# A change to a kernel

A Trainium2 kernel in raw Bass. Each change is traced through the code before it is run; then its result is given, and at the end why.

## The inputs

From the reference program:

~~~python
D_MODEL = 2048
BATCH = 1
SEQ = 256
DEPTH = 1
DEC_BATCH = 8
DEC_SEQ = 8
PAST_LEN = 2048
PAGE_SIZE = 128
DH = 128
H_A = 8
HKV_A = 2
H_IDX = 16
D_IDX = 64
TOPK_IDX = 256
H_B = 8
HKV_B = 2
MOBA_BLOCK = 256
MOBA_TOPK = 3
H_C = 8
DK_C = 128
DV_C = 256
N_BUCKETS = 32
MAX_DIST = 128
D_FF = 5504
CONV_W = 3
EPS = 1e-6
ROPE_BASE = 10000.0
Q_BLOCK_A = 128
Q_BLOCK_B = 16
RET_CHUNK = 128
SPLITS = (H_A * DH, HKV_A * DH, HKV_A * DH, H_IDX * D_IDX, D_IDX, H_IDX,
          H_B * DH, HKV_B * DH, HKV_B * DH,
          H_C * DK_C, H_C * DK_C, H_C * DV_C, H_C * DV_C,
          3 * D_MODEL)
N_IN = sum(SPLITS)
kernel_name = 'hybrid_dsa_moba_retention_convffn_step'
_drawn_inputs = setup_inputs
def setup_inputs(seed: int = 0) -> dict:
    key = jax.random.key(seed)
    ks = jax.random.split(key, 32)
    n_pages = PAST_LEN // PAGE_SIZE
    n_used = DEC_BATCH * n_pages
    n_pool = n_used + n_used // 4
    def nrm(k, shape, scale):
        return scale * jax.random.normal(k, shape, jnp.float32)
    return {
        'x_prompt': nrm(ks[0], (BATCH, SEQ, D_MODEL), 1.0),
        'x_sample': nrm(ks[1], (DEC_BATCH, DEC_SEQ, D_MODEL), 1.0),
        'cache_a_k': nrm(ks[2], (DEPTH, n_pool, PAGE_SIZE, HKV_A, DH), 1.0),
        'cache_a_v': nrm(ks[3], (DEPTH, n_pool, PAGE_SIZE, HKV_A, DH), 1.0),
        'cache_a_kidx': nrm(ks[4], (DEPTH, n_pool, PAGE_SIZE, D_IDX), 1.0),
        'cache_b_k': nrm(ks[5], (DEPTH, n_pool, PAGE_SIZE, HKV_B, DH), 1.0),
        'cache_b_v': nrm(ks[6], (DEPTH, n_pool, PAGE_SIZE, HKV_B, DH), 1.0),
        'state_ret': nrm(ks[7], (DEPTH, DEC_BATCH, H_C, DK_C, DV_C), 0.1),
        'state_conv': nrm(ks[8], (DEPTH, DEC_BATCH, CONV_W - 1, D_FF), 1.0),
        'page_table': jax.random.permutation(ks[9], n_pool)[:n_used].reshape(DEC_BATCH, n_pages).astype(jnp.int32),
        'rel_bias': nrm(ks[10], (N_BUCKETS, H_A + H_B), 0.1),
        'norm_mix': 1.0 + nrm(ks[11], (DEPTH, D_MODEL), 0.02),
        'w_in': nrm(ks[12], (DEPTH, D_MODEL, N_IN), D_MODEL ** -0.5),
        'ret_gn': 1.0 + nrm(ks[13], (DEPTH, H_C * DV_C), 0.02),
        'w_pa': nrm(ks[14], (DEPTH, H_A * DH, D_MODEL), (H_A * DH) ** -0.5),
        'w_pb': nrm(ks[15], (DEPTH, H_B * DH, D_MODEL), (H_B * DH) ** -0.5),
        'w_pc': nrm(ks[16], (DEPTH, H_C * DV_C, D_MODEL), (H_C * DV_C) ** -0.5),
        'w_out': nrm(ks[17], (DEPTH, D_MODEL, D_MODEL), D_MODEL ** -0.5),
        'norm_ffn': 1.0 + nrm(ks[18], (DEPTH, D_MODEL), 0.02),
        'ffn_up': nrm(ks[19], (DEPTH, D_MODEL, D_FF), D_MODEL ** -0.5),
        'ffn_gate': nrm(ks[20], (DEPTH, D_MODEL, D_FF), D_MODEL ** -0.5),
        'conv_w': nrm(ks[21], (DEPTH, CONV_W, D_FF), CONV_W ** -0.5),
        'conv_b': nrm(ks[22], (DEPTH, D_FF), 0.02),
        'ffn_down': nrm(ks[23], (DEPTH, D_FF, D_MODEL), D_FF ** -0.5),
        'norm_final': 1.0 + nrm(ks[24], (D_MODEL,), 0.02),
    }
def setup_inputs(seed=0):
    import zlib
    import numpy as np
    out = dict(_drawn_inputs(seed))
    spreads = {}
    factors = {'rel_bias': 3.631,
     'ret_gn': 7.763,
     'norm_ffn': 2.829,
     'conv_b': 5.413,
     'norm_final': 22.822,
     'cache_b_k': 3.86,
     'cache_b_v': 3.569,
     'cache_a_k': 2.745}
    for name, (base, spread) in spreads.items():
        noise = np.random.default_rng([zlib.crc32(name.encode()), seed]).standard_normal(out[name].shape)
        drawn = base * np.exp(spread * noise) if base else spread * noise
        out[name] = __import__('jax').numpy.asarray(drawn.astype(out[name].dtype))
    for name, factor in factors.items():
        out[name] = (out[name] * factor).astype(out[name].dtype)
    return out
~~~

## The kernel

This version passes the check below. Parts that the changes do not touch are left out, as marked.

~~~python
from contextlib import ExitStack
import numpy as np
import concourse.bass as bass
from concourse import mybir
ALU = mybir.AluOpType
ACT = mybir.ActivationFunctionType
F32 = mybir.dt.float32
F32R = mybir.dt.float32r
BF16 = mybir.dt.bfloat16
I32 = mybir.dt.int32
AX_X = mybir.AxisListType.X
P = 128
D = 2048
TP, NB, TS = 256, 8, 8
NS = NB * TS
T = TP + NS
KD = D // P
H, HKV, DH, GRP = 8, 2, 128, 4
HI, DI = 16, 64
PAST, PAGE = 2048, 128
NPG = PAST // PAGE
L = PAST + TS
DFF = 5504
TA = TP + 128
KF = DFF // P
EPS = 1e-6
SCALE = DH ** -0.5
RS = (DI * HI) ** -0.5
NEG = -1e30
TAKEN = -3e38
NBUCK = 32
RVEC = 512
RD0 = 255
KU = 8
SLOTS = 4
LEAD = 3
SP_LEAD = 6
NBANK = 2
O_A, O_B, O_C = 0, 8, 16
KF1 = 22
KF2 = KF - KF1
NPAIR = NB // 2
K_LOTS = 4
Y_PARTS = ((0, 4), (4, 8), (8, 11), (11, 13))
Y_POOL = (13, KD)
V_LOTS = 6
B_QA, B_KA, B_VA, B_QI, B_KI, B_QB, B_KB, B_VB = 0, 8, 10, 12, 20, 21, 29, 31
B_QC, B_KC, B_VC, B_GC, B_GA, B_GB, B_GG = 33, 41, 49, 65, 81, 97, 113
class Job:
    def __init__(self, kind, n, w, blk, src, k=KD, wk=0):
        self.kind, self.n, self.w, self.blk, self.src, self.k, self.wk = kind, n, w, blk, src, k, wk
        self.opens = n == 0 and kind in ("ki", "pc", "out", "d1", "d2")
        self.turns = 4 if kind == "ki" else 2 if self.opens else 1
        self.second = n == 1 and kind in ("pc", "out", "d1", "d2") or kind == "qi" and n == 0
class Unit:
    def __init__(self, job, at, k0, nk):
        self.job, self.at, self.k0, self.nk = job, at, k0, nk
        self.first, self.last = k0 == 0, k0 + nk == job.k
def all_jobs():
    jobs = [Job("ki", 0, "w_in", B_KI, "h")]
    jobs += [Job("qi", i, "w_in", B_QI + i, "h") for i in range(8)]
    for kind, q, k, v in (("a", B_QA, B_KA, B_VA), ("b", B_QB, B_KB, B_VB)):
        jobs += [Job(kind, 8 + i, "w_in", k + i, "h") for i in range(2)]
# ... lines 64 to 79 left out
def all_units(jobs):
    units = []
    for at, job in enumerate(jobs):
        parts = -(-job.k // KU)
        ends = [-(-job.k * i // parts) for i in range(parts + 1)]
        units.append([Unit(job, at, a, b - a) for a, b in zip(ends[:-1], ends[1:])])
    out, at = [], 0
    while at < len(jobs):
        turns = jobs[at].turns
        out += [x for some in zip(*units[at:at + turns]) for x in some]
        at += turns
    return out
JOBS = all_jobs()
UNITS = all_units(JOBS)
N_UNITS = len(UNITS)
JOB_AT = {(j.kind, j.n): i for i, j in enumerate(JOBS)}
UNIT_END = {(u.job.kind, u.job.n): i + 1 for i, u in enumerate(UNITS) if u.last}
G_END = UNIT_END["sig", 47]
S0 = 180
BEFORE = {"x": 0, "oc": 16, "oab": 32, "m": 34, "h2": 50, "y": 66}
def done(kind, n):
    return JOB_AT[kind, n] + 1
class Chain:
    def __init__(self, eng, sem):
        self.eng, self.sem, self.n = eng, sem, 0
    def __call__(self, ins):
        ins.then_inc(self.sem, 1)
        self.n += 1
        self.eng.wait_ge(self.sem, self.n)
def build(nc, a, out):
    ctx = ExitStack()
    with ctx:
        def sem(name):
            return ctx.enter_context(nc.semaphore(name))
        o_scr = nc.dram_tensor("o_scr", [32, P, T], F32).ap()
        r_scr = nc.dram_tensor("r_scr", [16, RVEC], F32).ap()
        rr_scr = nc.dram_tensor("rr_scr", [16, 16, RVEC], F32).ap()
        w_scr = nc.dram_tensor("w_scr", [HI, NS], F32).ap()
        sig_scr = nc.dram_tensor("sig_scr", [48, P, T], F32).ap()
        ps = ctx.enter_context(nc.psum_tensor("ps", [P, 8, 512], F32))
        bank = [ps[:, i, :] for i in range(8)]
        base = -(-nc.sbuf_base // 32) * 32
        slab = (nc.sbuf_usable_end - base) // 32 * 32 - 32
        ctx.enter_context(nc.sbuf_tensor("slab", [P, slab // 4], F32))
        class Region:
            def __init__(self, start, end):
                self.at, self.end = start, end
                assert base <= start and end <= base + slab, (start - base, end - base, slab)
            def __call__(self, name, shape, dt=F32):
                n = 2 if dt == BF16 else 4
                for x in shape[1:]:
                    n *= x
                t = nc.alloc_sbuf_tensor_at(name, shape, dt, offset=self.at)
                self.at += -(-n // 32) * 32
                assert self.at <= self.end, (name, self.at - base, self.end - base)
                return t
        fix = Region(base, base + 93184)
        ident = fix("ident", [P, P])
        ones = fix("ones", [P, P])
        gmix, gffn, gfin = fix("gmix", [P, KD]), fix("gffn", [P, KD]), fix("gfin", [P, KD])
        rstd = fix("rstd", [P, T])
# ... lines 141 to 143 left out
        epsc = fix("epsc", [P, 1])
# ... lines 145 to 149 left out
        R = fix.at
        def at(start, end):
            return Region(R + start, R + end)
# ... lines 153 to 246 left out
        ring_at = rg.at - R
        kpg = rg("kpg", [P, K_LOTS, 2, 4, HKV, PAGE])
        pr = rg("pr", [P, PAST])
        pT = rg("pT", [P, 2, 4, P])
        vpg = rg("vpg", [P, V_LOTS, 2, 2, 256])
        ro = at(ring_at + 32, 109376)
        oa_hi, oa_lo = ro("oa_hi", [P, 8, T], F32R), ro("oa_lo", [P, 8, T], F32R)
        misc_at = ro.at - R
        ob_hi, ob_lo = ro("ob_hi", [P, 8, T], F32R), ro("ob_lo", [P, 8, T], F32R)
        x1_at = ro.at - R
        x1 = ro("x1", [P, KD, T])
        ost = at(x1_at, x1_at + 20480)("ost", [P, 2, 8, T])
        m_hi = at(0, 20480)("m_hi", [P, KD, T], F32R)
        m_lo = at(ring_at + 32, ring_at + 20512)("m_lo", [P, KD, T], F32R)
        rq = at(109376, 114496)
        sq = rq("sq", [P, 2, T])
        sqa = rq("sqa", [P, T])
        term = rq("term", [P, T])
        y_hi = at(0, 28160)("y_hi", [P, KF1, T], F32R)
        y_lo = at(28160, 56320)("y_lo", [P, KF1, T], F32R)
        rf = at(misc_at, x1_at)
        cw = rf("cw", [P, 4, KF])
        cst = rf("cst", [P, KF, 16])
        cend = rf("cend", [P, KF, 18])
        ue = rf("ue", [P, 2, 338])
        cv = rf("cv", [P, 2, T])
        yv = rf("yv", [P, 2, T])
        yt = rf("yt", [P, 2, T])
        xg = Region(h_at, h_at + 20480)("xg", [P, KD, T])
        w_arrived = [sem(f"w_arrived{i}") for i in range(SLOTS)]
        w_hi_done, w_lo_done, w_used, bank_free = (sem(n) for n in ("w_hi_done", "w_lo_done", "w_used", "bank_free"))
        act_chain, dve_chain = sem("act_chain"), sem("dve_chain")
        x_arrived = [sem(f"x_arrived{i}") for i in range(4)]
        g_in, ident_in, r_in, idx_in, c_in, pt_in, s_in = (
            sem(n) for n in ("g_in", "ident_in", "r_in", "idx_in", "c_in", "pt_in", "s_in"))
        eps_set, rounded, split, x_sq, x_sqs, n_sum, n_root, n_rstd = (
            sem(n) for n in ("eps_set", "rounded", "split", "x_sq", "x_sqs", "n_sum", "n_root", "n_rstd"))
# ... lines 284 to 318 left out
        xg_done, y_done = sem("xg_done"), sem("y_done")
        stored, y_out, y_pool = sem("stored"), sem("y_out"), sem("y_pool")
        NPOOL = a["cache_a_k"].shape[1]
        W = {n: a[n] for n in ("w_in", "w_pa", "w_pb", "w_pc", "w_out", "ffn_up", "ffn_gate", "ffn_down")}
        X = {"h": (h_hi, h_lo), "oc": (h_hi, h_lo), "h2": (h_hi, h_lo), "oa": (oa_hi, oa_lo), "ob": (ob_hi, ob_lo),
             "m": (m_hi, m_lo), "y": (y_hi, y_lo)}
        z = (za, zb)
        def flat(x, how="p a b -> p (a b)"):
            return x.rearrange(how)
        def spread(x):
            return x.rearrange("p (g u) -> p g u", u=32)[:, :, 0:16]
        def parity(x, e):
            return x.rearrange("p (g u) -> p g u", u=32)[:, :, 8 * e:8 * e + 8]
        def by_two(x):
            return x.rearrange("p (g u) -> p g u", u=16)
        def job_bank(j):
            return j % NBANK + (4 if j in (2, 3) else 0)
        def pair_of(x):
            return (1, x) if x < NPAIR else (0, x - NPAIR)
        block = ctx.enter_context(nc.Block())
        @block.sync
        def _(sp):
            at = 0
            def transfer(v):
                x = UNITS[v]
                if v >= SLOTS:
                    sp.wait_ge(w_lo_done, v - SLOTS + 1)
                k0 = x.job.wk + x.k0
                sp.dma_start(w_raw[:, v % SLOTS, 0:x.nk * P], flat(W[x.job.w][x.job.blk][:, k0:k0 + x.nk, :]))\
                    .then_inc(w_arrived[v % SLOTS], 16)
            def dense(n):
                nonlocal at
                for _ in range(n):
                    if at + SP_LEAD < N_UNITS:
                        transfer(at + SP_LEAD)
                    at += 1
            def page_of(b, p):
                i = b * NPG + p
                return sp.value_load(pt_sb[0:1, i:i + 1], min_val=0, max_val=NPOOL - 1)
            def index_pages(i):
                c, p = i // NPAIR, i % NPAIR
                if i >= 4:
                    sp.wait_ge(ix_s, i - 3)
                for j in range(4):
                    page = page_of(p, 4 * c + j)
                    sp.dma_start(kix[0:DI, i % 4, j, :], a["cache_a_kidx"][0][bass.ds(page, 1), :, :]
                                 .rearrange("a p d -> (a p) d")).then_inc(kix_in[i % 4], 16)
            def k_pages(x, i0, i1):
                mx, p = pair_of(x)
                for i in range(i0, i1):
                    c, s, j = i // 8, i % 8 // 4, i % 4
                    lot = 4 * x + c
                    if lot >= K_LOTS and i % 8 == 0:
                        sp.wait_ge(lg_ps, lot - K_LOTS + 1)
                    page = page_of(2 * p + s, 4 * c + j)
                    sp.dma_start(kpg[:, lot % K_LOTS, s, j], a[("cache_a_k", "cache_b_k")[mx]][0][bass.ds(page, 1)]
                                 .rearrange("a p g d -> (a p) g d")).then_inc(k_in[lot % K_LOTS], 16)
            def gate_back(n):
                if n < 4:
                    sp.wait_ge(sig_out[n], 16 * 12)
                else:
                    kind, i = (("pc", "pa", "pb")[(n - 4) // 16], (n - 4) % 16)
                    sp.wait_ge(bank_free, done(kind, i))
                sp.dma_start(sg[:, n % 4, :], sig_scr[n]).then_inc(sg_in[n % 4], 16)
            def features(g):
                sp.dma_start(xT[:, 4 * g:4 * g + 4, :], a["x"][:, 4 * g:4 * g + 4, :]).then_inc(x_arrived[g], 16)
            features(0)
            transfer(0)
# ... lines 387 to 393 left out
            dense(25)
            sp.wait_ge(pt_in, 16)
            for i in range(16):
                index_pages(i)
                dense(1)
            for h in range(H):
                dense(75 + 12 * h - at - min(h, 1))
                if h == 0:
                    sp.wait_ge(pl_evac, 16)
                sp.wait_ge(c_qk, h)
                sp.wait_ge(bank_free, done("c", 6 * h + 1))
                for a0, b0 in ((0, DI), (DI, 0)):
                    sp.dma_start(zrot[a0:a0 + DI, :, :], zqk[h % 2][b0:b0 + DI, :, :]).then_inc(c_rot, 16)
            dense(78 + 12 * H - 10 - at)
            sp.wait_ge(kv_out[1], 16)
            sp.wait_ge(c_head, H - 1)
            for i in range(0, 16, 2):
                k_pages(0, i, i + 2)
                dense(1)
            dense(3)
            sp.wait_ge(c_head, H)
            sp.wait_ge(state_out[0], 16 * H // 2)
            for i in range(16, 32, 4):
                k_pages(0, i, i + 4)
                if at < S0:
                    dense(1)
            dense(S0 - at)
            while at < UNIT_END["pb", 15]:
                u, x = UNITS[at], (at - S0) // 12 + 1
                i = (at - S0) % 12
                if x < 2 * NPAIR:
                    k_pages(x, 32 * max(i - 1, 0) // 11, 32 * i // 11)
                if G_END - 2 <= at < G_END + 6 and at % 2 == G_END % 2:
                    gate_back((at - G_END) // 2 + 1)
                dense(1)
                if u.last and u.job.kind in ("pc", "pa", "pb"):
                    n = ("pc", "pa", "pb").index(u.job.kind) * 16 + u.job.n
                    if n >= 1 and n + 3 < 48:
                        gate_back(n + 3)
            dense(N_UNITS - at)
            for g, (k0, k1) in enumerate(Y_PARTS + (Y_POOL,)):
                if g < len(Y_PARTS):
                    sp.wait_ge(y_done, g + 1)
                else:
                    sp.wait_ge(y_pool, 1)
                sp.dma_start(out["y"][:, k0:k1, :], xg[:, k0:k1, :]).then_inc(y_out, 16)
            sp.wait_ge(y_out, 16 * (len(Y_PARTS) + 1))
        @block.gpsimd
        def _(pool):
            nst = [0]
            def load(dst, src, s):
                pool.dma_start(dst, src, allow_slow_non_contiguous=True).then_inc(s, 16)
            def store(dst, src, s=None):
                pool.dma_start(dst, src).then_inc(s or stored, 16)
                if s is None:
                    nst[0] += 1
            pool.wait_ge(x_arrived[2], 16)
            load(tabx[0:NBUCK, :], a["rel_bias"], r_in)
            load(onehot[:, :], a["c_onehot"], r_in)
            load(ident[:, :], a["c_ident"], ident_in)
            load(pt_sb[:, :], a["page_table"].rearrange("(o b) n -> o (b n)", o=1), pt_in)
            for dst, n in ((csel, "c_sel"), (causP, "c_causp")):
                load(dst[:, :, :], a[n], idx_in)
# ... lines 457 to 486 left out
            def load_strip(mx):
                for b in range(8):
                    load(strip[b:P:8, :, :], bass.AP(rr_scr.tensor, mx * H * 16 * RVEC + RD0 - P - b,
                                                     [[RVEC - 8, 16], [16 * RVEC, H], [1, 384]]), strip_in)
# ... lines 491 to 499 left out
            def state_of(x, h):
                return x[0][:, h:h + 1, :, :].rearrange("b o d v -> d (b o) v")
# ... lines 502 to 514 left out
            def keys_out(mx):
                pool.wait_ge(bank_free, done("ab"[mx], 7))
                store(out["kv_" + "ab"[mx]], z[mx][:, 8:12, :], kv_out[mx])
            def prompt(mx):
                for n in range(8):
                    if mx == 0 and n == 6:
                        pool.wait_ge(pl_evac, 8)
                        load_strip(1)
                    pool.wait_ge(po_evac, 8 * mx + n + 1)
                    t, hp, i = n // 4, n % 4, 8 * mx + n
                    o = (O_A, O_B)[mx] + 2 * hp
                    store(o_scr[o:o + 2, :, t * P:(t + 1) * P].rearrange("b p t -> p b t"), oP[:, i % 4, :, :], oP_out[i % 4])
# ... lines 527 to 579 left out
            load(x1[:, :, :], a["x"], x1_in)
            pool.wait_ge(w_used, UNIT_END["pb", 15])
            load(cw[:, 0:3, :], a["conv_w"], cw_in)
            load(cw[:, 3, :], a["conv_b"], cw_in)
            load(cst[:, :, :], a["state_conv"], cw_in)
            def add_squares(i, total):
                pool.wait_ge(sq_done, total + 1)
                if i == 0:
                    ins = nc.gpsimd.tensor_copy(sqa[:, :], sq[:, total % 2, :])
                else:
                    ins = nc.gpsimd.tensor_tensor(sqa[:, :], sqa[:, :], sq[:, total % 2, :], ALU.add)
                ins.then_inc(sqa_done, 1)
                pool.wait_ge(sqa_done, total + 1)
# ... lines 593 to 595 left out
            def before(f):
                if f >= 2:
                    pool.wait_ge(cv_made, f - 1)
                    pool.wait_ge(cend_done, 2 * f - 2)
                nc.gpsimd.tensor_copy(ue[:, f % 2, 258:338].rearrange("p (r t) -> p r t", t=10)[:, :, 0:2],
                                      cst[:, f, :].rearrange("p (r t) -> p r t", t=2)).then_inc(ue_pre, 1)
            before(0)
            for f in range(KF):
                if f + 1 < KF:
                    before(f + 1)
                pool.wait_ge(ue_done, 2 * f + 2)
                nc.gpsimd.tensor_copy(cend[:, f, 0:2], ue[:, f % 2, 256:258]).then_inc(cend_done, 1)
                nc.gpsimd.tensor_copy(cend[:, f, 2:18].rearrange("p (r t) -> p r t", t=2),
                                      ue[:, f % 2, 258:338].rearrange("p (r t) -> p r t", t=10)[:, :, 8:10])\
                    .then_inc(cend_done, 1)
            pool.wait_ge(cend_done, 2 * KF)
            store(out["conv_end"], cend[:, :, :])
            pool.wait_ge(n_sum, 2)
            for i in range(KD - 1):
                add_squares(i, KD + i)
            k0, k1 = Y_POOL
            pool.wait_ge(n_rstd, 3)
            pool.wait_ge(xg_done, KD)
            nc.gpsimd.tensor_tensor(xg[:, k0:k1, :], xg[:, k0:k1, :], rstd[:, :].unsqueeze(1).to_broadcast([P, k1 - k0, T]),
                                    ALU.mult).then_inc(y_pool, 1)
            pool.wait_ge(stored, 16 * nst[0])
            pool.wait_ge(kv_out[0], 16)
            pool.wait_ge(kv_out[1], 16)
            pool.wait_ge(ki_out, 16)
        @block.tensor
        def _(pe):
            mmul, turn = nc.tensor.matmul, nc.tensor.transpose
            at = 0
            last_in_bank = {}
            def dense(n):
                nonlocal at
                for _ in range(n):
                    x = UNITS[at]
                    job, q = x.job, job_bank(x.at)
                    if x.first:
                        if q in last_in_bank:
                            pe.wait_ge(bank_free, last_in_bank[q] + 1)
                        last_in_bank[q] = x.at
                    news = job.opens or job.second
                    if job.kind == "qi" and news:
                        pe.wait_ge(split, x.k0 + x.nk)
                    elif job.kind == "pc" and job.second:
                        pe.wait_ge(split, BEFORE["oc"] + x.k0 + x.nk)
                    elif job.kind in ("pa", "pb") and job.n == 0:
                        pe.wait_ge(split, BEFORE["oab"] + (1 if job.kind == "pa" else 2))
                    elif job.kind == "out" and news:
                        pe.wait_ge(split, BEFORE["m"] + x.k0 + x.nk)
                    elif job.kind == "up" and job.n == 0:
                        pe.wait_ge(split, BEFORE["h2"] + x.k0 + x.nk)
                    elif job.kind in ("d1", "d2") and news:
                        pe.wait_ge(split, BEFORE["y"] + job.wk + x.k0 + x.nk)
                    pe.wait_ge(w_lo_done, at + 1)
                    s = at % SLOTS
                    xh, xl = X[job.src]
                    for k in range(x.nk):
                        cols = slice(k * P, (k + 1) * P)
                        if job.kind == "ki":
                            pe.wait_ge(split, x.k0 + k + 1)
                        elif job.kind == "pc" and job.opens:
                            pe.wait_ge(split, BEFORE["oc"] + x.k0 + k + 1)
                        for t, (wp, xp) in enumerate(((w_hi, xh), (w_hi, xl), (w_lo, xh))):
                            mm = mmul(bank[q][:, 0:T], wp[:, s, cols], xp[:, x.k0 + k, :],
                                      start=(x.first and k == 0 and t == 0), stop=(x.last and k == x.nk - 1 and t == 2))
                    mm.then_inc(w_used, 1)
                    at += 1
            def sums(b, *src):
                for i, x in enumerate(src):
                    mm = mmul(bank[b][:, 0:T], ones[:, :], x, start=(i == 0), stop=(i == len(src) - 1))
                return mm
            pe.wait_ge(eps_set, 1)
            dense(5)
            pe.wait_ge(x_sqs, 1)
            mmul(bank[2][:, 0:T], ones[:, :], sqx[:, 0, :], start=True, stop=True).then_inc(n_sum, 1)
            dense(1)
            pe.wait_ge(r_in, 32)
            pe.wait_ge(eps_set, 2)
            mmul(bank[3][0:16, :], tabx[:, :], onehot[:, :], start=True, stop=True).then_inc(r_ps, 1)
            dense(12)
            pe.wait_ge(ident_in, 16)
# ... lines 680 to 685 left out
            pe.wait_ge(bank_free, done("qi", 7))
            pe.wait_ge(n_root, 1)
            pe.wait_ge(r_made, 1)
            for n in range(16):
# ... lines 690 to 861 left out
            def sample(x):
# ... lines 863 to 899 left out
                for two in range(3):
# ... lines 901 to 906 left out
                    if two == 1:
                        turn(bank[6][:, P:2 * P], pn[:, :], ident[:, :]).then_inc(t_ps, 1)
                    for j in (2 * two - 2, 2 * two - 1) if two else ():
                        if j % 2:
# ... lines 911 to 927 left out
                        mmul(bank[7][:, 0:P], pTn[:, :], vnd[mx][:, :], start=False, stop=True, skip_group_check=True)\
                            .then_inc(av_done, 1)
                    dense((1, 4, 1)[two])
                pe.wait_ge(on_done, x + 1)
                turn(bank[7][:, P:2 * P], pr[:, 0:P], ident[:, :]).then_inc(ot_ps, 1)
                dense(1)
            dense(S0 - at)
            pe.wait_ge(near_done, 1)
            for x in range(2 * NPAIR):
                if x == NPAIR:
                    pe.wait_ge(m16_done, 1)
                sample(x)
            assert at == S0 + 96, at
            dense(UNIT_END["up", 0] - at)
            pe.wait_ge(sqa_done, KD)
            sums(2, sqa[:, :]).then_inc(n_sum, 1)
            dense(N_UNITS - at)
            pe.wait_ge(sqa_done, 2 * KD - 1)
            pe.wait_ge(sq_done, 2 * KD)
            sums(3, sqa[:, :], sq[:, (2 * KD - 1) % 2, :]).then_inc(n_sum, 1)
        @block.scalar
        def _(act):
            A = Chain(act, act_chain)
            fn = nc.scalar.activation
            at = 0
            hi_at = 0
            def high(v):
                if v >= SLOTS:
                    act.wait_ge(w_used, v - SLOTS + 1)
                act.wait_ge(w_arrived[v % SLOTS], 16 * (v // SLOTS + 1))
                n = UNITS[v].nk * P
                fn(w_hi[:, v % SLOTS, 0:n], w_raw[:, v % SLOTS, 0:n], ACT.Copy).then_inc(w_hi_done, 1)
            def evacuated(j):
                job = JOBS[j]
                if job.kind == "sig":
                    act.wait_ge(bank_free, j + 1)
                    fn(sg[:, job.n % 4, :], sg[:, job.n % 4, :], ACT.Sigmoid).then_inc(sig_done, 1)
                elif job.kind == "pb":
                    act.wait_ge(m_done, job.n + 1)
                    fn(m_hi[:, job.n, :], m_f[:, job.n, :], ACT.Copy).then_inc(rounded, 1)
                elif job.kind == "out":
                    act.wait_ge(bank_free, j + 1)
                    if job.n == 0:
                        act.wait_ge(s_in, 80)
                    fn(h_hi[:, job.n, :], x1[:, job.n, :], ACT.Copy, scale=gffn[:, job.n:job.n + 1]).then_inc(rounded, 1)
                    squares(job.n, job.n)
                elif job.kind == "gate":
                    act.wait_ge(bank_free, j + 1)
                    fn(y_hi[:, job.n % KF1, :], yt[:, job.n % 2, :], ACT.Copy).then_inc(rounded, 1)
                elif job.kind == "d2":
                    act.wait_ge(bank_free, j + 1)
                    squares(job.n, KD + job.n)
                    fn(xg[:, job.n, :], x1[:, job.n, :], ACT.Copy, scale=gfin[:, job.n:job.n + 1]).then_inc(xg_done, 1)
            def squares(i, total):
                if total >= 2:
                    act.wait_ge(sqa_done, total - 1)
                fn(sq[:, total % 2, :], x1[:, i, :], ACT.Square).then_inc(sq_done, 1)
            def later(j):
                job = JOBS[j]
                if job.kind == "sig":
                    act.wait_ge(sig_done, job.n + 1)
                    act.dma_start(sig_scr[job.n], sg[:, job.n % 4, :]).then_inc(sig_out[job.n % 4], 16)
                elif job.kind == "up":
                    act.wait_ge(cv_made, job.n + 1)
                    if job.n >= 2:
                        act.wait_ge(split, BEFORE["y"] + job.n - 1)
                    fn(yv[:, job.n % 2, :], cv[:, job.n % 2, :], ACT.Gelu).then_inc(g_done, 1)
            def dense(n):
                nonlocal at
                for _ in range(n):
                    if at == G_END:
                        split_c()
                    if at + LEAD < N_UNITS:
                        high(at + LEAD)
                    if at >= 1 and UNITS[at - 1].last:
                        evacuated(UNITS[at - 1].at)
                    if at >= 2 and UNITS[at - 2].last:
                        later(UNITS[at - 2].at)
                    at += 1
# ... lines 1007 to 1010 left out
            for k in range(KD):
                if k % 4 == 0:
                    act.wait_ge(x_arrived[k // 4], 16)
                fn(h_hi[:, k, :], xT[:, k, :], ACT.Copy, scale=gmix[:, k:k + 1]).then_inc(rounded, 1)
                if k == 2:
                    high(0)
# ... lines 1017 to 1063 left out
            def prompt(mx, per):
# ... lines 1065 to 1075 left out
                for n in range(10):
# ... lines 1077 to 1093 left out
                    if n >= 2:
# ... lines 1095 to 1097 left out
                        if i >= 4:
                            act.wait_ge(oP_out[i % 4], 16 * (i // 4))
                        fn(flat(oP[:, i % 4, :, :]), bank[6 + m % 2][:, 0:256], ACT.Copy).then_inc(po_evac, 1)
                    dense(per)
            prompt(0, 2)
# ... lines 1103 to 1105 left out
            def retention(h):
# ... lines 1107 to 1109 left out
                fn(flat(vnP[:, :, :]), bank[5], ACT.Copy)
                fn(vnS[:, :], bank[3][:, 0:256], ACT.Copy).then_inc(c_vn, 1)
                act.wait_ge(bank_free, done("c", 6 * h + 5))
                fn(zg[i][:, :, :], zg[i][:, :, :], ACT.Silu).then_inc(c_silu, 1)
                dense(2)
                act.wait_ge(c_s, h + 1)
                fn(s_mid[:, :], bank[4][:, 0:256], ACT.Copy).then_inc(c_mid, 1)
                dense(2)
                act.wait_ge(c_o, h + 1)
# ... lines 1119 to 1123 left out
                act.wait_ge(c_sq, h + 1)
                fn(stC[:, 0, 0:3], stC[:, 0, 0:3], ACT.Sqrt, bias=epsc[:, :], scale=1.0 / 256).then_inc(c_root, 1)
                dense(7)
            dense(0)
            for h in range(H):
                retention(h)
            def split_c():
                act.wait_ge(oc_in, 16 * 4)
                for k in range(KD):
                    if k % KU == 0:
                        act.wait_ge(w_used, G_END - 1 + k // KU)
                    fn(h_hi[:, k, :], oc_f[:, k, :], ACT.Copy).then_inc(rounded, 1)
            def sample(x):
                mx, p = pair_of(x)
# ... lines 1138 to 1155 left out
                for c in (0, 2):
                    act.wait_ge(t_ps, 5 * x + c + 1)
                    act.wait_ge(v_used, 8 * x + c)
                    fn(flat(pT[:, 0, :, :]), bank[2 + c], ACT.Copy).then_inc(pT_even, 1)
                    dense(1)
                dense(4)
                act.wait_ge(ot_ps, x + 1)
                fn(od[mx][:, :, 2 * p * TS:(2 * p + 2) * TS].rearrange("p h (b q) -> p b h q", q=TS),
                   bank[7][:, P:2 * P].rearrange("p (b h q) -> p b h q", b=2, h=H), ACT.Copy).then_inc(ot_evac, 1)
                dense(1)
            dense(S0 - at)
            for x in range(2 * NPAIR):
                sample(x)
            assert at == S0 + 96, at
            dense(6)
            act.wait_ge(oab_in, 32)
            for m in range(2):
                fn((oa_hi, ob_hi)[m][:, :, :], ost[:, m, :, :], ACT.Copy).then_inc(rounded, 1)
            dense(UNIT_END["up", 0] - at)
            act.wait_ge(n_sum, 2)
            fn(rstd[:, :], bank[2][:, 0:T], ACT.Sqrt, bias=epsc[:, :], scale=1.0 / D).then_inc(n_root, 1)
            dense(N_UNITS - at)
            evacuated(len(JOBS) - 1)
            act.wait_ge(n_sum, 3)
            fn(rstd[:, :], bank[3][:, 0:T], ACT.Sqrt, bias=epsc[:, :], scale=1.0 / D).then_inc(n_root, 1)
        @block.vector
        def _(dve):
            V = Chain(dve, dve_chain)
            tt, stt, ts = nc.vector.tensor_tensor, nc.vector.scalar_tensor_tensor, nc.vector.tensor_scalar
            copy, reduce = nc.vector.tensor_copy, nc.vector.tensor_reduce
            at = 0
            behind = iter(())
            pace = 0
            def low(v):
                dve.wait_ge(w_hi_done, v + 1)
                n, s = UNITS[v].nk * P, v % SLOTS
                tt(w_lo[:, s, 0:n], w_raw[:, s, 0:n], w_hi[:, s, 0:n].bitcast(F32), ALU.subtract).then_inc(w_lo_done, 1)
            def evacuate(j, end):
                job, psum = JOBS[j], bank[job_bank(j)][:, 0:T]
                kind, n = job.kind, job.n
                dve.wait_ge(w_used, end)
                if kind == "ki":
                    dve.wait_ge(n_rstd, 1)
                    ins = tt(zki[:, :], psum, rstd[:, :], ALU.mult)
                elif kind == "qi":
# ... lines 1201 to 1245 left out
                elif kind == "up":
                    u = ue[:, n % 2, :]
                    if n == 0:
                        dve.wait_ge(n_rstd, 2)
                    else:
                        dve.wait_ge(cend_done, 2 * max(n - 1, 0))
                    tt(u[:, 2:2 + TP], psum[:, 0:TP], rstd[:, 0:TP], ALU.mult).then_inc(ue_done, 1)
                    tt(u[:, 258:338].rearrange("p (r t) -> p r t", t=10)[:, :, 2:10],
                       psum[:, TP:T].rearrange("p (r t) -> p r t", t=TS),
                       rstd[:, TP:T].rearrange("p (r t) -> p r t", t=TS), ALU.mult).then_inc(bank_free, 1)
                    dve.wait_ge(bank_free, j + 1)
                    dve.sem_inc(ue_done, 1)
# ... lines 1258 to 1296 left out
            def dense(n):
                nonlocal at
                for _ in range(n):
                    if at == G_END:
                        split_c(0, KU)
                        evacuate(UNITS[at - 1].at, at)
                        split_c(KU, KD)
                    if at + LEAD < N_UNITS:
                        low(at + LEAD)
                    if at >= 1 and UNITS[at - 1].last and at != G_END:
                        evacuate(UNITS[at - 1].at, at)
                    if at >= 2 and UNITS[at - 2].last:
                        later(UNITS[at - 2].at)
                    for _ in range(pace):
                        next(behind, None)
                    at += 1
            def take8(vals, rows, best):
                V(nc.vector.max(best[0:rows, :], vals))
                yield
                V(nc.vector.match_replace(vals, best[0:rows, :], vals, TAKEN))
                yield
            def choose():
                for t in range(2):
                    nk = (t + 1) * P
                    for _ in range(TP // 4 // 8):
                        yield from take8(accP[:, t, 0:nk], P, top8)
                    ts(sel16[:, t, 0:nk], accP[:, t, 0:nk], TAKEN, NEG, ALU.not_equal, ALU.mult).then_inc(sel_done, 1)
                    yield
                dve.wait_ge(sc_done, 5)
                for _ in range(256 // 8):
                    yield from take8(score[:, :], P, top8b)
                ts(m16[:, :], score[:, :], TAKEN, NEG, ALU.not_equal, ALU.mult).then_inc(m16_done, 1)
                yield
# ... lines 1330 to 1502 left out
            assert at == 174, at
            def split_c(k0, k1):
                for k in range(k0, k1):
                    dve.wait_ge(rounded, BEFORE["oc"] + k + 1)
                    tt(h_lo[:, k, :], oc_f[:, k, :], h_hi[:, k, :].bitcast(F32), ALU.subtract).then_inc(split, 1)
            def sample(x):
# ... lines 1509 to 1534 left out
                if mx == 1:
                    ts(bias[:, 0:8], stS[:, 3, 0:8], top[:, 9:10], None, ALU.subtract)
                    ts(bias[:, 8:9], top[:, 9:10], -1.0, None, ALU.mult).then_inc(mx_done, 1)
                else:
                    ts(bias[:, 0:1], top[:, 9:10], -1.0, None, ALU.mult).then_inc(mx_done, 1)
                dense(4)
                dve.wait_ge(ex_done, x + 1)
# ... lines 1542 to 1546 left out
                for c in (1, 3):
                    dve.wait_ge(t_ps, 5 * x + c + 1)
                    dve.wait_ge(v_used, 8 * x + (4 if c == 3 else 0))
                    copy(flat(pT[:, 1, :, :]), bank[2 + c]).then_inc(pT_odd, 1)
                    if c == 3:
# ... lines 1552 to 1557 left out
                dense(2)
            dense(S0 - at)
            for x in range(2 * NPAIR):
                sample(x)
            assert at == S0 + 96, at
            dense(6)
            for m in range(2):
                dve.wait_ge(rounded, BEFORE["oab"] + m + 1)
                tt((oa_lo, ob_lo)[m][:, :, :], ost[:, m, :, :], (oa_hi, ob_hi)[m][:, :, :].bitcast(F32), ALU.subtract)\
                    .then_inc(split, 1)
            dense(UNIT_END["up", 0] - at)
            V(nc.vector.memset(ue[:, :, 0:2], 0.0))
            dve.wait_ge(n_root, 2)
            nc.vector.reciprocal(rstd[:, :], rstd[:, :]).then_inc(n_rstd, 1)
            dve.wait_ge(cw_in, 48)
            dense(N_UNITS - at)
            evacuate(len(JOBS) - 1, N_UNITS)
            dve.wait_ge(n_root, 3)
            nc.vector.reciprocal(rstd[:, :], rstd[:, :]).then_inc(n_rstd, 1)
            dve.wait_ge(n_rstd, 3)
            dve.wait_ge(xg_done, KD)
            for k0, k1 in Y_PARTS:
                tt(xg[:, k0:k1, :], xg[:, k0:k1, :], rstd[:, :].unsqueeze(1).to_broadcast([P, k1 - k0, T]), ALU.mult)\
                    .then_inc(y_done, 1)
def constants():
    f = np.float32
    c = {"c_ident": np.eye(P, dtype=f)}
    pos = np.concatenate([np.arange(TP), np.tile(PAST + np.arange(TS), NB)]).astype(f)
    inv = f(10000.0) ** (-np.arange(0, DH, 2, dtype=f) / f(DH))
    ang = pos[None, :] * inv[:, None].astype(f)
    c["c_cos"] = np.concatenate([np.cos(ang)] * 2).astype(f)
    c["c_sin"] = np.concatenate([-np.sin(ang), np.sin(ang)]).astype(f)
    lg = np.log1p(-np.exp2(-5.0 - np.arange(H)))
    i = np.arange(P, dtype=np.float64)
    diff = i[None, :] - i[:, None]
    c["c_intrap"] = np.where(diff[:, None, :] >= 0, np.exp(np.maximum(diff, 0)[:, None, :] * lg[None, :, None]), 0).astype(f)
    r, q = np.arange(NS) // TS, np.arange(NS) % TS
    d8 = q[None, :] - q[:, None]
    ok = (r[None, :] == r[:, None]) & (d8 >= 0)
    place = 32 * (r // 2) + 8 * (r % 2) + q
    c["c_intras"] = np.zeros((P, H, P), f)
    c["c_intras"][place[:, None], :, place[None, :]] = np.where(
        ok[:, :, None], np.exp(np.maximum(d8, 0)[:, :, None] * lg[None, None, :]), 0)
    c["c_cross"] = np.broadcast_to(np.exp((i + 1)[None, :] * lg[:, None]), (P, H, P)).astype(f)
    c["c_tailp"] = np.exp((P - 1 - i)[:, None] * lg[None, :]).astype(f)
    c["c_tails"] = np.zeros((P, H, 2), f)
    c["c_tails"][place, :, r % 2] = np.exp((TS - 1 - q)[:, None] * lg[None, :])
    c["c_decay"] = np.broadcast_to(np.exp(np.array([P, TS])[:, None] * lg[None, :]), (P, 2, H)).astype(f)
    dist = RD0 - np.arange(RVEC)
    n = np.maximum(dist, 0)
    half = NBUCK // 2
    nf = np.maximum(n, 1).astype(f)
    large = half + (np.log(nf / f(half)) / f(np.log(128 / half)) * f(NBUCK - half)).astype(np.int32)
    bucket = np.where(n < half, n, np.minimum(large, NBUCK - 1))
    one = np.zeros((NBUCK + 1, RVEC), f)
    one[np.where(dist < 0, NBUCK, bucket), np.arange(RVEC)] = 1
    c["c_onehot"] = one
    k = np.arange(TP)
    qpos = np.arange(P)[:, None] + P * np.arange(2)[None, :]
    c["c_causp"] = np.where(k[None, None, :] <= qpos[:, :, None], 0, NEG).astype(f)
    srow = 32 * (2 * (r % NPAIR % 2) + r // NPAIR) + TS * (r % NPAIR) + q
    c["c_causs"] = np.zeros((P, TS), f)
    c["c_causs"][srow] = np.where(np.arange(TS)[None, :] <= q[:, None], 0, NEG)
    hq, s32 = np.arange(P) % TS, np.arange(32)
    c["c_sel"] = ((s32[None, None, :] // TS == np.arange(NB)[None, :, None] % NPAIR)
                  & (s32[None, None, :] % TS == hq[:, None, None])).astype(f)
    half_of, pair = np.arange(P) // NS, np.arange(NPAIR)
    own = 2 * pair[None, :] + half_of[:, None]
    c["c_bmask"] = np.where(own[:, :, None] == np.arange(NB)[None, None, :], 0, NEG).reshape(P, NPAIR * NB).astype(f)
    c["c_gmask"] = np.where(np.arange(P)[:, None] % NS // 32 == np.arange(HKV)[None, :], 0, NEG).astype(f)
    e = (r[:, None, None] == own.T[None, :, :]) & (q[:, None, None] == hq[None, None, :])
    c["c_ecur"] = np.zeros((P, NPAIR, P), np.uint16)
    c["c_ecur"][srow] = np.where(e, 0x3F80, 0)
    return {n: np.ascontiguousarray(v) for n, v in c.items()}
_INS = ['cache_a_v', 'cache_b_v', 'state_ret', 'page_table', 'rel_bias']
_OUTS = [("y", (P, KD, T)), ("kv_a", (P, 4, T)), ("ki", (DI, T)), ("kv_b", (P, 4, T)),
         ("ret_p", (1, 1, H, DH, 256)), ("ret_s", (1, NB, H, DH, 256)), ("conv_end", (P, KF, 18))]
def lay_in(x):
    def features(v):
        v = np.asarray(v)
        return v.reshape(v.shape[0], -1, P).transpose(2, 1, 0)
    def blocks(v):
        return features(np.asarray(v).reshape(1, -1))[:, :, 0]
    def keys_last(v):
        v = np.asarray(v)
        return v.swapaxes(2, v.ndim - 1)
    def tiles(w):
        k, n = w.shape
        return w.reshape(k // P, P, n // P, P).transpose(2, 1, 0, 3)
# ... lines 1647 to 1662 left out
    def rows(v):
        return v.transpose(2, 1, 0).reshape(v.shape[2], -1)
# ... lines 1665 to 1674 left out
def kernel(**inputs):
# ... lines 1676 to 1679 left out
    for name, x in [(n, inputs[n]) for n in _INS] + sorted(lay_in(inputs).items()) + sorted(constants().items()):
        x = np.ascontiguousarray(x)
        arrays[f"in_{name}"] = x
        a[name] = nc.dram_tensor(f"in_{name}", x.shape, mybir.dt.from_np(x.dtype), kind="ExternalInput").ap()
    for name, shape in _OUTS:
        out[name] = nc.dram_tensor(f"out_{name}", shape, F32, kind="ExternalOutput").ap()
# ... lines 1686 to 1689 left out
~~~

## The check

Each version is built for the chip and then run in the instruction-level simulator with its race detector on. The run must end, and the outputs must be finite and agree with the reference within bounds. A version can fail by a data race, a semaphore race, a deadlock, NaN or inf, wrong values, a read of memory that it has not written, or a refusal by the build. The simulator fills memory that was never written with NaN and refuses most reads of bytes that still belong to an earlier tile.

## Change 1, to the kernel above

~~~diff
--- before.py
+++ after.py
@@ -41,8 +41,9 @@
 KF2 = KF - KF1
 NPAIR = NB // 2
 K_LOTS = 4
-Y_PARTS = ((0, 4), (4, 8), (8, 11), (11, 13))
-Y_POOL = (13, KD)
+Y_PARTS = ((0, 1), (1, 2), (2, 4), (4, 6), (6, 8), (8, 10), (10, 12), (12, 14))
+Y_POOL = (14, KD)
+SUM_LOTS = ((0, P), (P, 2 * P), (T - P, T))
 V_LOTS = 6
 B_QA, B_KA, B_VA, B_QI, B_KI, B_QB, B_KB, B_VB = 0, 8, 10, 12, 20, 21, 29, 31
 B_QC, B_KC, B_VC, B_GC, B_GA, B_GB, B_GG = 33, 41, 49, 65, 81, 97, 113
@@ -262,6 +263,7 @@
         sq = rq("sq", [P, 2, T])
         sqa = rq("sqa", [P, T])
         term = rq("term", [P, T])
+        by_token = at(rq.at - R - 1280, rq.at - R - 1088)("by_token", [P, 2, 24])
         y_hi = at(0, 28160)("y_hi", [P, KF1, T], F32R)
         y_lo = at(28160, 56320)("y_lo", [P, KF1, T], F32R)
         rf = at(misc_at, x1_at)
@@ -431,11 +433,9 @@
                     if n >= 1 and n + 3 < 48:
                         gate_back(n + 3)
             dense(N_UNITS - at)
-            for g, (k0, k1) in enumerate(Y_PARTS + (Y_POOL,)):
-                if g < len(Y_PARTS):
-                    sp.wait_ge(y_done, g + 1)
-                else:
-                    sp.wait_ge(y_pool, 1)
+            for g in range(0, len(Y_PARTS), 2):
+                k0, k1 = Y_PARTS[g]
+                sp.wait_ge(y_done, g + 1)
                 sp.dma_start(out["y"][:, k0:k1, :], xg[:, k0:k1, :]).then_inc(y_out, 16)
             sp.wait_ge(y_out, 16 * (len(Y_PARTS) + 1))
         @block.gpsimd
@@ -614,7 +614,7 @@
             for i in range(KD - 1):
                 add_squares(i, KD + i)
             k0, k1 = Y_POOL
-            pool.wait_ge(n_rstd, 3)
+            pool.wait_ge(n_root, 4)
             pool.wait_ge(xg_done, KD)
             nc.gpsimd.tensor_tensor(xg[:, k0:k1, :], xg[:, k0:k1, :], rstd[:, :].unsqueeze(1).to_broadcast([P, k1 - k0, T]),
                                     ALU.mult).then_inc(y_pool, 1)
@@ -943,8 +943,19 @@
             sums(2, sqa[:, :]).then_inc(n_sum, 1)
             dense(N_UNITS - at)
             pe.wait_ge(sqa_done, 2 * KD - 1)
+            for g, (t0, t1) in enumerate(SUM_LOTS):
+                mmul(bank[3 + g][:, 0:8], sqa[:, t0:t1], ones[:, 0:8], start=True, stop=False)
             pe.wait_ge(sq_done, 2 * KD)
-            sums(3, sqa[:, :], sq[:, (2 * KD - 1) % 2, :]).then_inc(n_sum, 1)
+            for g, (t0, t1) in enumerate(SUM_LOTS):
+                mm = mmul(bank[3 + g][:, 0:8], sq[:, (2 * KD - 1) % 2, t0:t1], ones[:, 0:8], start=False, stop=True)
+            mm.then_inc(n_sum, 1)
+            pe.wait_ge(n_rstd, 3)
+            for b in (2, 6):
+                for g, (t0, t1) in enumerate(SUM_LOTS):
+                    n = T - 2 * P if g == 1 else P
+                    mm = mmul(bank[b][:, t0:t0 + n], by_token[:, 1, 8 * g:8 * g + 1].to_broadcast([P, P]), ident[:, 0:n],
+                              start=True, stop=True)
+                mm.then_inc(n_sum, 1)
         @block.scalar
         def _(act):
             A = Chain(act, act_chain)
@@ -1174,10 +1185,22 @@
             dense(UNIT_END["up", 0] - at)
             act.wait_ge(n_sum, 2)
             fn(rstd[:, :], bank[2][:, 0:T], ACT.Sqrt, bias=epsc[:, :], scale=1.0 / D).then_inc(n_root, 1)
+            dense(UNIT_END["d2", 0] - at)
+            A(fn(by_token[:, 0, 0:1], epsc[:, :], ACT.Sqrt))
             dense(N_UNITS - at)
             evacuated(len(JOBS) - 1)
             act.wait_ge(n_sum, 3)
-            fn(rstd[:, :], bank[3][:, 0:T], ACT.Sqrt, bias=epsc[:, :], scale=1.0 / D).then_inc(n_root, 1)
+            fn(by_token[:, 0, :].rearrange("p (g u) -> p g u", u=8), ps[:, 3:6, 0:8], ACT.Sqrt, bias=epsc[:, :], scale=1.0 / D).then_inc(n_root, 1)
+            act.wait_ge(n_sum, 5)
+            fn(rstd[:, :], bank[6][:, 0:T], ACT.Copy).then_inc(n_root, 1)
+            for g in range(1, len(Y_PARTS), 2):
+                k0, k1 = Y_PARTS[g]
+                act.wait_ge(y_done, g + 1)
+                act.dma_start(out["y"][:, k0:k1, :], xg[:, k0:k1, :]).then_inc(y_out, 16)
+                if g == 3:
+                    k0, k1 = Y_POOL
+                    act.wait_ge(y_pool, 1)
+                    act.dma_start(out["y"][:, k0:k1, :], xg[:, k0:k1, :]).then_inc(y_out, 16)
         @block.vector
         def _(dve):
             V = Chain(dve, dve_chain)
@@ -1573,11 +1596,11 @@
             dense(N_UNITS - at)
             evacuate(len(JOBS) - 1, N_UNITS)
             dve.wait_ge(n_root, 3)
-            nc.vector.reciprocal(rstd[:, :], rstd[:, :]).then_inc(n_rstd, 1)
-            dve.wait_ge(n_rstd, 3)
-            dve.wait_ge(xg_done, KD)
+            nc.vector.reciprocal(by_token[:, 1, :], by_token[:, 0, :]).then_inc(n_rstd, 1)
+            dve.wait_ge(n_sum, 4)
             for k0, k1 in Y_PARTS:
-                tt(xg[:, k0:k1, :], xg[:, k0:k1, :], rstd[:, :].unsqueeze(1).to_broadcast([P, k1 - k0, T]), ALU.mult)\
+                dve.wait_ge(xg_done, k1)
+                tt(xg[:, k0:k1, :], xg[:, k0:k1, :], bank[2][:, 0:T].unsqueeze(1).to_broadcast([P, k1 - k0, T]), ALU.mult)\
                     .then_inc(y_done, 1)
 def constants():
     f = np.float32
~~~

### Trace

1. Hunks in order.
 - Constants: `Y_PARTS` becomes eight parts covering 0..14, `Y_POOL` becomes (14, 16), and `SUM_LOTS` is ((0,128),(128,256),(192,320)), since T = 320.
 - SBUF: new `by_token` [P, 2, 24], F32, placed from `rq.at`.
 - SP: stores only even parts; the wait on `y_pool` leaves SP.
 - Pool: waits `n_root` 4 instead of `n_rstd` 3.
 - PE: token-major sums into banks 3, 4, 5, then a broadcast into banks 2 and 6; `n_sum` rises to 5.
 - ACT: an early Sqrt, a Sqrt over three banks, a Copy of bank 6 to `rstd`, then the odd stores and the pool store.
 - DVE: reciprocal in `by_token`, multiplies from bank 2, waits on `xg_done` per part.

2. Where does `by_token` lie? `rq = at(109376, 114496)` holds `sq` 2560, `sqa` 1280 and `term` 1280 bytes, so `rq.at - R` = 114496. `by_token` is 113216..113408, which is 192 bytes = 2*24*4. It starts exactly at `term` and leaves `sq` and `sqa` alone. The region `ro` ends at 109376 at most, so `x1` does not reach it. The start is a multiple of 32 relative to R, and the allocation fits its Region exactly.

3. Is `term` still live when ACT first writes there? That write, `A(fn(by_token[:, 0, 0:1], epsc[:, :], ACT.Sqrt))`, comes after `dense(UNIT_END["d2", 0] - at)`. The users of `term` are in left-out lines of `evacuate` or `later`. The printed FFN code works on `ue`, `cv`, `yv`, `yt`, and the printed mix code on `m_f`, so no printed line uses `term` in the down projection. Earlier DVE uses in the mix are ordered before ACT by `m_done` and later `bank_free` waits. Nothing printed shows a conflict; the unseen lines leave some risk.

4. Sums. `mmul(bank[3 + g][:, 0:8], sqa[:, t0:t1], ones[:, 0:8], start=True, stop=False)` has stationary [128 features, 128 tokens] and moving [128, 8], so partition m of the output holds the sum for token t0+m, in 8 equal columns. Each group sits in its own bank, so three open groups do not clear each other's bits. `sqa_done` 31: Pool ran `add_squares(i, KD + i)` for i = 0..14, giving 16 + 15 = 31. The last square is total 31, slot 1, which is `(2 * KD - 1) % 2`, guarded by `sq_done` 32. All 16 features are counted once.

5. Do banks 3, 4 and 5 have other users now? `job_bank` gives 0 or 1, plus 4 only for jobs 2 and 3. The last dense evacuation reads bank 0 or 1. The sample phase used banks 2..5 through `pT` copies by ACT and DVE; those precede the `rounded` and `split` increments for `oab` in each engine's order, and PE waited on `split` before `pa`. No overlap remains.

6. Only the last matmul increments `n_sum` to 3. TensorE matmuls complete in program order, as the Trainium skill's TensorE page states, so banks 3 and 4 are complete too.

7. ACT reads `ps[:, 3:6, 0:8]` as [P,3,8] and writes `by_token[:, 0, :]` as [P,3,8]. The Trainium skill's advanced details page says one instruction may read several PSUM banks on trn2. All 128 partitions and 8 columns of each bank are written. The overlap with the earlier one-column write is ordered by the `A` chain's wait. `n_root` goes from 2 to 3.

8. DVE waits `n_root` 3, reads half 0 and writes half 1 of `by_token`; `n_rstd` goes 2 to 3. All 24 columns of half 0 were written by the Sqrt. The sum is divided by D with eps added, so no zero arises.

9. Broadcast: PE waits `n_rstd` 3. With the stationary `by_token[:, 1, 8g:8g+1].to_broadcast([P, P])` and moving `ident[:, 0:n]`, out[m, j] = value[j]. g=0: columns 0..128, tokens 0..127. g=1: n = 320-256 = 64, columns 128..192, tokens 128..191 from lot base 128. g=2: n = 128, columns 192..320, tokens 192..319 from lot base 192. All 320 columns are covered once with the right token.
 Three `start=True` matmuls share one bank. Each start clears bits, not data, and each group is one closed matmul over disjoint columns, so nothing is lost. A zero step in a stationary operand: the Trainium skill does not say it is barred; the partition step in dim 0 stays one row and the later step is an element step of 0. Both operands are F32.

10. Is bank 2 free? It was last written for the FFN norm and read by ACT at `n_root` 2, long ordered before PE's wait on `n_rstd` 3. Bank 6's last readers are in the sample phase, ordered as in step 5.

11. `mm.then_inc(n_sum, 1)` lies inside the `b` loop: bank 2 gives 4, bank 6 gives 5. DVE waits 4 and reads bank 2 while PE writes bank 6: different banks. ACT waits 5 and reads bank 6 while DVE reads bank 2: different banks again. Only PE increments `n_sum`, so no other increment can meet these waits.

12. DVE multiply: `xg` from SBUF and `bank[2][:, 0:T].unsqueeze(1)` from PSUM. One PSUM tensor input is allowed; the output is SBUF. Could `xg` be unwritten? `dve.wait_ge(xg_done, k1)` gives 1, 2, 4, ..., 14, and ACT increments in job order 0..15. The first part needs feature 0 only, and the last needs up to 13. Covered.

13. `rstd` is now written by ACT's Copy from bank 6. DVE's last reads of it are in the `gate` evacuations, ordered before by DVE's order, `n_rstd` 3, PE, and `n_sum` 5. Pool reads it after `n_root` 4, which only that Copy supplies. Pool touches features 14..16, disjoint from DVE's 0..14, and waits `xg_done` 16.

14. Removed waits: DVE's on `n_rstd` 3 protected its own `rstd` write, which is gone; DVE's `xg_done` KD is replaced by part waits; SP's `y_pool` wait moved to ACT, ahead of the pool store.

15. Stores: SP sends g = 0, 2, 4, 6; ACT sends 1, 3, 5, 7 and, at g == 3, the pool part. Each waits `y_done` g+1, which DVE supplies in order up to 8. That is 4 + 4 + 1 = 9 DMAs, and SP waits `y_out` 16*9 = 144. Every increment is needed, so two queues sharing the semaphore cannot satisfy it early. All 16 features are stored once.

16. Cycle check: ACT runs `evacuated(len(JOBS) - 1)` (last square, last `xg`) before waiting `n_sum` 3; PE needs `sq_done` 32 for that. Then ACT 3, DVE 3, PE 4 and 5, ACT 4, Pool, ACT store. ACT's wait on `y_pool` depends on `n_root` 4, which ACT has already issued. Nothing waits backwards.

17. Weighing: no fault follows from printed lines. The riskiest access is `by_token` over `term`, separated in time by the mix being over before the `d2` jobs; next is the bank 2 read beside PE's bank 6 writes, which are in different banks. The forecast is that the version passes.

Verdict before the run: it passes the check (chance of passing: 87 in 100).

### Result

The version passed the check. It also gave the right result on a Trainium2 chip.

## Why change 1 passed

A near version failed with a data race:

~~~text
PsumBankConflict: PSUM bank conflict (core 0): DVE READ(ps) and the earlier Activation READ(ps) both use PSUM bank 2, partitions 0-31, and nothing orders them: the earlier instruction is Activation instruction #1186 and engine DVE is only synchronized with Activation instructions through #1185.
Prior Instruction I-31813 : ACT Activation wait:S[n_sum]>=4 out=[dt.float32@rstd_54_set:[[320, 128], [1, 320]]] in=[dt.float32@ps_set+1024:[[4096, 128], [1, 320]], 0, 1, 0] func=ActivationFunctionType.Copy  update:S[n_root]++1
[cut]
~~~

From that version to this one (the hunks that bear on the fault; 2 others are left out):

~~~diff
--- before.py
+++ after.py
@@ -944,16 +945,16 @@
             pe.wait_ge(sqa_done, 2 * KD - 1)
             for g, (t0, t1) in enumerate(SUM_LOTS):
-                mmul(bank[3][:, 8 * g:8 * g + 8], sqa[:, t0:t1], ones[:, 0:8], start=True, stop=False, skip_group_check=True)
+                mmul(bank[3 + g][:, 0:8], sqa[:, t0:t1], ones[:, 0:8], start=True, stop=False)
             pe.wait_ge(sq_done, 2 * KD)
             for g, (t0, t1) in enumerate(SUM_LOTS):
-                mm = mmul(bank[3][:, 8 * g:8 * g + 8], sq[:, (2 * KD - 1) % 2, t0:t1], ones[:, 0:8], start=False, stop=True,
-                          skip_group_check=True)
+                mm = mmul(bank[3 + g][:, 0:8], sq[:, (2 * KD - 1) % 2, t0:t1], ones[:, 0:8], start=False, stop=True)
             mm.then_inc(n_sum, 1)
             pe.wait_ge(n_rstd, 3)
-            for g, (t0, t1) in enumerate(SUM_LOTS):
-                n = T - 2 * P if g == 1 else P
-                mm = mmul(bank[2][:, t0:t0 + n], by_token[:, 1, 8 * g:8 * g + 1].to_broadcast([P, P]), ident[:, 0:n],
-                          start=True, stop=True)
-            mm.then_inc(n_sum, 1)
+            for b in (2, 6):
+                for g, (t0, t1) in enumerate(SUM_LOTS):
+                    n = T - 2 * P if g == 1 else P
+                    mm = mmul(bank[b][:, t0:t0 + n], by_token[:, 1, 8 * g:8 * g + 1].to_broadcast([P, P]), ident[:, 0:n],
+                              start=True, stop=True)
+                mm.then_inc(n_sum, 1)
         @block.scalar
         def _(act):
@@ -1190,10 +1191,15 @@
             evacuated(len(JOBS) - 1)
             act.wait_ge(n_sum, 3)
-            fn(by_token[:, 0, :], bank[3][:, 0:24], ACT.Sqrt, bias=epsc[:, :], scale=1.0 / D).then_inc(n_root, 1)
-            act.wait_ge(n_sum, 4)
-            fn(rstd[:, :], bank[2][:, 0:T], ACT.Copy).then_inc(n_root, 1)
-            k0, k1 = Y_POOL
-            act.wait_ge(y_pool, 1)
-            act.dma_start(out["y"][:, k0:k1, :], xg[:, k0:k1, :]).then_inc(y_out, 16)
+            fn(by_token[:, 0, :].rearrange("p (g u) -> p g u", u=8), ps[:, 3:6, 0:8], ACT.Sqrt, bias=epsc[:, :], scale=1.0 / D).then_inc(n_root, 1)
+            act.wait_ge(n_sum, 5)
+            fn(rstd[:, :], bank[6][:, 0:T], ACT.Copy).then_inc(n_root, 1)
+            for g in range(1, len(Y_PARTS), 2):
+                k0, k1 = Y_PARTS[g]
+                act.wait_ge(y_done, g + 1)
+                act.dma_start(out["y"][:, k0:k1, :], xg[:, k0:k1, :]).then_inc(y_out, 16)
+                if g == 3:
+                    k0, k1 = Y_POOL
+                    act.wait_ge(y_pool, 1)
+                    act.dma_start(out["y"][:, k0:k1, :], xg[:, k0:k1, :]).then_inc(y_out, 16)
         @block.vector
         def _(dve):
~~~

The easiest place to break is the end of the kernel, where two engines need the same reciprocal root from PSUM at once. DVE multiplies `xg` by `bank[2][:, 0:T]`, while ACT copies the row into `rstd` for Pool.

The near version's PE loop wrote only bank 2. Its ACT then ran `act.wait_ge(n_sum, 4)` and read bank 2, and DVE was released by the same value. The message names that pair: DVE READ and Activation READ of bank 2, partitions 0-31, with DVE synchronized only through #1185 and the Copy being #1186. That two reads conflict comes from the message, and the Trainium skill's PSUM page agrees: two engines on one bank and quadrant collide, reads included.

Here `for b in (2, 6):` writes the row twice. Bank 2 brings `n_sum` to 4 and releases DVE; bank 6 brings it to 5 and releases ACT, which reads `bank[6][:, 0:T]`. The two readers sit in different banks, and DVE's bank 2 reads are in a different bank from PE's bank 6 writes; ACT's bank 6 read is ordered after those writes by `n_sum` 5.

The same diff also moves the three sum groups from bank 3 to `bank[3 + g]`. By the PSUM page, three open groups with `start=True` in one bank clear each other's bits, so the near version likely also lost partial sums. Its message does not show this.

The trace in hindsight. Step 11 decided it: bank 2 for DVE at `n_sum` 4, bank 6 for ACT at 5. Step 4 closed the open-group risk that the near version carried. 

Recounted: `by_token` is 2*24*4 = 192 bytes at 113216; `y_out` needs 4 + 4 + 1 = 9 stores, 144.

Step 3 (`term` no longer live) rested on left-out lines of `evacuate` or `later`, and steps 5 and 10 partly on left-out lines of `sample`. The pass settles these for the checker. The right result on the chip agrees. Step 9 left open the zero-step stationary operand; the build, the simulator and the chip run accepted it here.

To carry over. When a change lets two engines consume one PSUM result, check that their reads are ordered or lie in different banks, since two unordered reads of one bank and quadrant conflict. Also check that accumulation groups open at the same time do not each start in one bank and quadrant.
